# A change to a kernel

A Trainium2 kernel in raw Bass. Each change is traced through the code before it is run; then its result is given, and at the end why.

## The inputs

From the reference program:

~~~python
D_MODEL = 1024
BATCH = 1
SEQ = 1024
DEPTH = 1
DEC_BATCH = 8
DEC_SEQ = 8
PAST_LEN = 8192
PAGE_SIZE = 128
D_MIX = D_MODEL
POOL_WIDTH = D_MIX // 2
POOL_WINDOWS = (2, 4, 8, 16)
N_POOL_GROUPS = len(POOL_WINDOWS)
POOL_GROUP = POOL_WIDTH // N_POOL_GROUPS
POOL_BUF = max(POOL_WINDOWS) - 1
GLA_WIDTH = D_MIX - POOL_WIDTH
GLA_HEADS = 4
GLA_HEAD_V = GLA_WIDTH // GLA_HEADS
GLA_HEAD_K = GLA_HEAD_V // 2
GLA_KEY = GLA_HEADS * GLA_HEAD_K
GLA_GATE_RANK = 16
GLA_GATE_NORM = 16.0
GLA_CHUNK = 64
IN_SIZES = (POOL_WIDTH, GLA_KEY, GLA_KEY, GLA_WIDTH, GLA_GATE_RANK, GLA_WIDTH)
D_IN = sum(IN_SIZES)
D_FF = 2816
N_ADA = 9
EPS = 1e-6
kernel_name = "hymba_pool_gla_macaron_adaln_step"
_drawn_inputs = setup_inputs
def setup_inputs(seed: int = 0) -> dict:
    key = jax.random.key(seed)
    ks = jax.random.split(key, 24)
    def nrm(k, shape, scale=1.0):
        return jax.random.normal(k, shape, jnp.float32) * scale
    return {
        "x_prompt": nrm(ks[0], (BATCH, SEQ, D_MODEL)),
        "x_sample": nrm(ks[1], (DEC_BATCH, DEC_SEQ, D_MODEL)),
        "state_pool": nrm(ks[2], (DEPTH, DEC_BATCH, POOL_BUF, POOL_WIDTH)),
        "state_gla": nrm(ks[3], (DEPTH, DEC_BATCH, GLA_HEADS, GLA_HEAD_K, GLA_HEAD_V), 0.5),
        "c_prompt": nrm(ks[4], (BATCH, D_MODEL)),
        "c_sample": nrm(ks[5], (DEC_BATCH, D_MODEL)),
        "ln_ffn1": 1.0 + nrm(ks[6], (DEPTH, D_MODEL), 0.05),
        "ln_mix": 1.0 + nrm(ks[7], (DEPTH, D_MODEL), 0.05),
        "ln_ffn2": 1.0 + nrm(ks[8], (DEPTH, D_MODEL), 0.05),
        "w_ada": nrm(ks[9], (DEPTH, D_MODEL, N_ADA * D_MODEL), 0.5 * D_MODEL ** -0.5),
        "b_ada": nrm(ks[10], (DEPTH, N_ADA * D_MODEL), 0.01),
        "w_ffn1_up": nrm(ks[11], (DEPTH, D_MODEL, 2 * D_FF), D_MODEL ** -0.5),
        "w_ffn1_down": nrm(ks[12], (DEPTH, D_FF, D_MODEL), D_FF ** -0.5),
        "w_in": nrm(ks[13], (DEPTH, D_MODEL, D_IN), D_MODEL ** -0.5),
        "w_gk2": nrm(ks[14], (DEPTH, GLA_GATE_RANK, GLA_KEY), GLA_GATE_RANK ** -0.5),
        "b_gk2": nrm(ks[15], (DEPTH, GLA_KEY), 0.1),
        "w_pool": nrm(ks[16], (DEPTH, N_POOL_GROUPS, POOL_GROUP, POOL_GROUP), POOL_GROUP ** -0.5),
        "pool_scale": 1.0 + nrm(ks[17], (DEPTH, POOL_WIDTH), 0.1),
        "gla_norm": 1.0 + nrm(ks[18], (DEPTH, GLA_HEAD_V), 0.05),
        "w_out": nrm(ks[19], (DEPTH, D_MIX, D_MODEL), D_MIX ** -0.5),
        "w_ffn2_up": nrm(ks[20], (DEPTH, D_MODEL, 2 * D_FF), D_MODEL ** -0.5),
        "w_ffn2_down": nrm(ks[21], (DEPTH, D_FF, D_MODEL), D_FF ** -0.5),
        "ln_final": 1.0 + nrm(ks[22], (D_MODEL,), 0.05),
    }
def setup_inputs(seed=0):
    import zlib
    import numpy as np
    out = dict(_drawn_inputs(seed))
    spreads = {}
    factors = {'ln_ffn1': 5.772, 'ln_ffn2': 8.0, 'pool_scale': 9.245, 'gla_norm': 25.813}
    for name, (base, spread) in spreads.items():
        noise = np.random.default_rng([zlib.crc32(name.encode()), seed]).standard_normal(out[name].shape)
        drawn = base * np.exp(spread * noise) if base else spread * noise
        out[name] = __import__('jax').numpy.asarray(drawn.astype(out[name].dtype))
    for name, factor in factors.items():
        out[name] = (out[name] * factor).astype(out[name].dtype)
    return out
~~~

## The kernel

This version passes the check below. Parts that the changes do not touch are left out, as marked.

~~~python
from contextlib import ExitStack
import numpy as np
import concourse.bass as bass
from concourse import mybir
F32 = mybir.dt.float32
F32R = mybir.dt.float32r
U32 = mybir.dt.uint32
ALU = mybir.AluOpType
ACT = mybir.ActivationFunctionType
P = 128
D = 1024
KT = D // P
SEQ = 1024
NSEQ, TSEQ = 8, 8
NS = NSEQ * TSEQ
TOK = SEQ + NS
F = 2816
NF = F // P
FB = 2
NB = NF // FB
CH0 = (0, 384, 768)
CHN = (384, 384, 320)
NC = 3
CMAX = 384
LASTP = CHN[2] - NS
HEADS, DK, DV = 4, 64, 128
GC = 64
PW = (2, 4, 8, 16)
HALO = 15
EW = HALO + LASTP + NSEQ * (HALO + TSEQ)
SB = HALO + LASTP
SW = HALO + TSEQ
EPS = 1e-6
NADA = 9
AU = 512
NAU = NADA * D // AU
AU_FIRST = NAU - NB
V_U, V_Q, V_K, V_V, V_GLR, V_OG = 0, 512, 768, 1024, 1536, 1552
PROJ = ([("glr", 0, V_GLR)] + [("k", j, V_K + P * j) for j in range(2)] + [("q", j, V_Q + P * j) for j in range(2)]
        + [("v", j, V_V + P * j) for j in range(4)] + [("og", j, V_OG + P * j) for j in range(4)]
        + [("u", j, V_U + P * j) for j in range(4)])
NPROJ = len(PROJ)
WSTART = 5
UNITS = []
# ... lines 45 to 49 left out
NU = len(UNITS)
_w = [[("p", _c, 3), ("p", _c, 4)] + [("w", _c - 1, _k) for _k in range(7)] for _c in range(NC)]
_p = [("p", 0, _u) for _u in range(10)]
NORMS = {4: (1, _p[:4], _p[5], _p[6:]), 5: (2, _w[1][:4], _w[1][4], _w[1][5:]), 6: (0, _w[2][:4], _w[2][4], _w[2][5:]),
         7: (1, [("w", 1, 7), ("p", 2, 5)], ("p", 2, 7), [("p", 2, _u) for _u in range(8, 12)])}
LAST_NORM = (4, 5, 7)
CORE = {10: "K0", 11: "U0", 12: "O0 K1", 13: "U1 Q0", 14: "O1 K2", 15: "U2 Q1", 16: "O2"}
IDX = {(kind, j): i for i, (kind, j, _) in enumerate(PROJ)}
RING = 3
W_F1, W_MIX, W_F2 = 0, NB * 6, NB * 6 + NU
NWS = 3
NYST = 4
NX = 9
LATE = (0, 3, 6, KT)
PAIRS = (3, 3, 2)
R_BADA, R_LN1, R_LNM, R_LN2, R_BGK, R_PS, R_GN, R_END = 0, 72, 80, 88, 96, 98, 102, 103
C_ID, C_RM, C_RATIO, C_CM, C_SM, C_SEQ, C_SEL, C_END = 0, 128, 576, 636, 700, 764, 772, 782
# ... lines 67 to 80 left out
    def __init__(self, eng, sem):
        self.eng, self.sem, self.n, self.base, self.start = eng, sem, 0, None, 0
    def loop(self, i, per):
        self.base, self.start, self.per = i * per, self.n, per
    def end_loop(self, trips):
        assert self.n - self.start == self.per, (self.n - self.start, self.per)
        self.n = self.start + self.per * trips
        self.base = None
    def __call__(self, ins):
        self.n += 1
        ins.then_inc(self.sem, 1)
        self.eng.wait_ge(self.sem, self.n if self.base is None else self.base + self.n)
def program(nc, i, o):
    es = ExitStack()
    def sem(name):
        return es.enter_context(nc.semaphore(name))
    def sb(name, shape, dt=F32, ctx=es):
        return ctx.enter_context(nc.sbuf_tensor(name, shape, dt))
    with es:
# ... lines 100 to 111 left out
        def tb(k):
            return tmp[:, k * CMAX:(k + 1) * CMAX]
        with ExitStack() as ffn:
            wh = sb("wh", [P, 6, 1024], F32R, ffn)
# ... lines 116 to 129 left out
            ai2 = sb("ai2", [P, AU_FIRST - 4, KT, AU], F32, start)
        with ExitStack() as end:
            yst = sb("yst", [P, NYST, D], F32, end)
        with ExitStack() as mix:
            qs = sb("qs", [P, 2, CMAX], F32, mix)
            ks = sb("ks", [P, 2, CMAX], F32, mix)
            bs = sb("bs", [P, 2, CMAX], F32, mix)
            t1 = sb("t1", [P, 2, CMAX], F32, mix)
            vs = sb("vs", [P, 3, 512], F32, mix)
            og = sb("og", [P, 4, CMAX], F32, mix)
            E = sb("E", [P, 4, EW], F32, mix)
            attS = sb("attS", [P, 4, P], F32, mix)
            S = sb("S", [P, 3, 2, DV], F32, mix)
            S0 = sb("S0", [P, 2, NSEQ, DV], F32, mix)
            mwh = sb("mwh", [P, 2, 1024], F32R, mix)
            mwl = sb("mwl", [P, 2, 1024], F32R, mix)
            kdT = sb("kdT", [P, 2 * P], F32, mix)
            rows = sb("rows", [P, 512], F32, mix)
            TA = sb("TA", [P, EW], F32, mix)
            TB = sb("TB", [P, EW], F32, mix)
            wp = sb("wp", [P, 4, P], F32, mix)
            wg = sb("wg", [16, 2 * P], F32, mix)
            halo = sb("halo", [P, 4, HALO], F32, mix)
            vtmp = sb("vtmp", [P, CMAX], F32, mix)
            bl = sb("bl", [P, 2, 12], F32, mix)
            dec = sb("dec", [P, 2, 12], F32, mix)
        glr = vtmp
        kx = t1[0:NS, :, :].rearrange("p j n -> p (j n)")
        ps = [es.enter_context(nc.psum_tensor(f"bank{b}", [P, 512], F32)) for b in range(8)]
        s_x = [sem(f"x_loaded{k}") for k in range(NX)]; s_ai = [sem(f"first_ada_weights{k}") for k in range(AU_FIRST)]
# ... lines 160 to 164 left out
        s_ada = sem("ada_unit_stored"); s_coef = sem("norm_coefficients")
        s_ws = [sem(f"weight_loaded{k}") for k in range(NWS)]
        s_whi = sem("weight_high"); s_wsp = sem("weight_split")
        s_up = [sem("up_done1"), sem("up_done2")]; s_down = [sem("down_done1"), sem("down_done2")]
        s_silu = [sem("silu1"), sem("silu2")]; s_a = [sem("act_product1"), sem("act_product2")]
        s_ahi = [sem("act_high1"), sem("act_high2")]; s_act = [sem("act_split1"), sem("act_split2")]
        s_xacc = [sem("residual1"), sem("residual2")]
# ... lines 172 to 191 left out
        def sample_rows(g):
            return E[:, g, SB:SB + NSEQ * SW].rearrange("p (s w) -> p s w", w=SW)
        def sample_u(g):
            return sample_rows(g)[:, :, HALO:SW]
        def seqs(ap):
            return ap.rearrange("p (s t) -> p s t", t=TSEQ)
        def norm_bank(q):
            return ps[7] if q >= 3 else ps[4 + q]
        def x_rows(t):
            if t < 3:
                return xin[:, t, :]
            return ws[:, t - 3, :] if t < 6 else tmp[:, D * (t - 6):D * (t - 5)]
        def square(q, k):
            return tb(6 + k % 2) if q < 3 else tb((0, 1, 3, 4)[k % 4])
        def turned(t, a):
            return ps[2 * (t if t < 2 else (t - 2) % 4) + a]
        def cols(w, c0):
            return w[:, c0:c0 + P].rearrange("(k p) n -> p k n", p=P)
        def unit_of(u, by_chunk):
            return (u % FB, u // FB) if by_chunk else divmod(u, NC)
        def block_order(which, last):
            return (0, 1, 2, -1, 3, 4, -2, 5, -3) if which == 0 and last else (0, 1, 2, 3, 4, 5, -1, -2, -3)
        def ada_unit(u):
            return i["w_ada"][:, AU * u:AU * (u + 1)].rearrange("(k p) n -> p k n", p=P)
        @block.sync
        def _(sp):
            sp.dma_start(cst[:, :], i["const"]).then_inc(s_cst, 16)
            for t in range(NX):
# ... lines 220 to 223 left out
            def load_w(n, slot, src):
                if not isinstance(n, int) or n >= NWS:
                    sp.wait_ge(s_wsp, n - NWS + 1)
                sp.dma_start(ws[:, slot, :].rearrange("p (k n) -> p k n", n=P) if len(src.shape) == 3 else ws[:, slot, :],
                             src).then_inc(s_ws[slot], 16)
            def load_ada(n, slot, src):
                if not isinstance(n, int) or n >= 2:
                    sp.wait_ge(s_apc, n - 1)
                sp.dma_start(aws[:, slot, :], src).then_inc(s_aw[slot], 16)
            def ffn_tiles(up, down, base, b, adas=None):
                srcs = []
                for f in range(FB):
# ... lines 236 to 240 left out
                for t, src in enumerate(srcs):
                    load_w(b * 6 + (base + t), (base + t) % NWS, src)
                    if adas == "start" and t == NWS - 1:
                        for u in range(4, AU_FIRST):
                            sp.dma_start(ai2[:, u - 4, :, :], ada_unit(u)).then_inc(s_ai[u], 16)
                        sp.dma_start(o["pool_s"][0, :, 0:HALO - TSEQ, :], i["state_pool"][0, :, TSEQ:HALO, :]).then_inc(s_cp, 16)
                if adas is not None:
                    for k in range(KT):
# ... lines 249 to 254 left out
            for g, (kind, c, u) in enumerate(UNITS):
                if g == NU - 3:
                    sp.wait_ge(m_uc, 1)
                    sp.dma_start(o["pool_p"][0, 0, :, :], rows[0:HALO, :]).then_inc(m_ust, 16)
                    sp.wait_ge(m_uc, 2)
                    sp.dma_start(o["pool_s"][0, :, HALO - TSEQ:HALO, :], rows[NS:2 * NS, :]).then_inc(m_ust, 16)
                    sp.wait_ge(g_s, 16)
                    for j in range(2):
# ... lines 263 to 265 left out
                if g == NWS - 1:
                    sp.wait_ge(s_down[0], 24 * NB)
                    sp.wait_ge(s_act[0], 6 * NB)
                    sp.dma_start(wg[:, :], i["w_gk2"]).then_inc(m_ld, 16)
                    sp.dma_start(wp[:, :, :], i["w_pool"].rearrange("g p n -> p g n")).then_inc(m_ld, 16)
                    sp.dma_start(rows[0:NSEQ * HALO, :], i["state_pool"].rearrange("a b r d -> (a b r) d")).then_inc(m_ld, 16)
                    for j in range(2):
                        sp.dma_start(S0[:, j, :, :], i["state_gla"][0, :, 2 * j:2 * j + 2, :, :]
                                     .rearrange("s h d e -> (h d) s e")).then_inc(m_ld, 16)
            sp.wait_ge(g_s0, NSEQ)
            for j in range(2):
                sp.dma_start(o["gla_s"][0, :, 2 * j:2 * j + 2, :, :].rearrange("s h d e -> (h d) s e"),
                             S0[:, j, :, :]).then_inc(m_st, 16)
            sp.wait_ge(s_down[0], 24 * NB)
            ffn_tiles(i["w_ffn2_up"], i["w_ffn2_down"], W_F2, 0)
            with sp.Fori(1, NB) as b:
# ... lines 282 to 296 left out
        def _(pe):
            def split_product(out, w_hi, w_lo, x_hi, x_lo, depth, x_ready=None):
                for k in range(depth):
                    if x_ready is not None:
                        pe.wait_ge(n_lo, x_ready + k + 1)
                    for a, (l, r) in enumerate(((w_hi, x_hi), (w_hi, x_lo), (w_lo, x_hi))):
                        mm = pe.matmul(out, l(k), r(k), start=(k == 0 and a == 0), stop=(k == depth - 1 and a == 2))
                return mm
            def ada_rows(bank, k, w):
                q = k % 4
                return pe.matmul(bank[32 * q:32 * q + 32, :], csT[:, k, :], w, start=(k < 4), stop=(k >= 4))
            def ada_piece(n, k, slot):
                pe.wait_ge(s_aw[slot], n * 64 + 16 * (k // 2 + 1))
                ada_rows(ps[7], k, aws[:, slot, :]).then_inc(s_apc, 1)
            def ada_select(bank):
                for a in range(4):
                    mm = pe.matmul(bank[:, 10 * a:10 * a + 10], aev[:, P * a:P * (a + 1)], cst[:, C_SEL:C_SEL + 10],
                                   start=True, stop=True)
                mm.then_inc(s_asel, 1)
            def ones_sum(q, n):
                pe.wait_ge(n_add, KT * (q + 1))
                if q >= 4:
                    pe.wait_ge(n_v, q)
                pe.matmul(norm_bank(q)[:, 0:n], ones[:, :], tb(2)[:, 0:n], start=True, stop=True).then_inc(n_ss, 1)
            def ffn(which, base, b, q0, adas, first, last):
                whi = lambda s: (lambda k: wh[:, s, P * k:P * (k + 1)])
                wlo = lambda s: (lambda k: wl[:, s, P * k:P * (k + 1)])
                by_chunk = first or (which == 0 and last)
                def up(u):
                    f, c = unit_of(u, by_chunk)
                    sl = slice(CH0[c], CH0[c] + CHN[c])
                    if first and f == 0:
                        pe.wait_ge(n_lo, KT * (q0 + c + 1))
                    if c == 0:
                        pe.wait_ge(s_wsp, b * 6 + (base + 2 * f + 2))
                    if first and which == 1 and u == 1:
                        pe.wait_ge(m_x, KT * NC)
                        pe.wait_ge(g_s0, NSEQ)
                    if not (first and u < 2):
                        pe.wait_ge(s_a[which], b * 6 + (u - 1))
                    for half in range(2):
                        bank = ps[2 * (u % 2) + half][:, 0:CHN[c]]
                        s = 2 * f + half
                        mm = split_product(bank, whi(s), wlo(s), lambda k: hh[:, k, sl], lambda k: hl[:, k, sl], KT)
                    mm.then_inc(s_up[which], 1)
                    if first and which == 1 and u == 0:
                        ones_sum(q0 + 2, CHN[2])
                    if adas:
                        if u < 4:
                            if u == 0:
                                pe.wait_ge(s_ada, b + AU_FIRST)
                            ada_piece(b, 2 * u, 0)
                            ada_piece(b, 2 * u + 1, 1)
                def down(c):
                    if c == 0:
                        pe.wait_ge(s_wsp, b * 6 + (base + 6))
                    sl = slice(CH0[c], CH0[c] + CHN[c])
                    pe.wait_ge(s_act[which], b * 6 + (2 * c + 2 if which == 0 and last else 4 + c))
                    for m in range(KT):
                        n = KT * c + m
                        if not (first and n < 3):
                            pe.wait_ge(s_xacc[which], b * 24 + (n - 2))
                        split_product(ps[4 + n % 3][:, 0:CHN[c]], lambda k: wh[:, 4 + k, P * m:P * (m + 1)],
                                      lambda k: wl[:, 4 + k, P * m:P * (m + 1)], lambda k: ah[:, k, sl],
                                      lambda k: al[:, k, sl], FB).then_inc(s_down[which], 1)
                        if which == 1 and last and n == 20:
                            final_turn(2)
                        if which == 0 and last and n == 11:
                            pe.wait_ge(s_aevc, NAU)
                            ada_select(ps[7])
                        if which == 0 and last and n == 15:
                            pe.wait_ge(s_ada, NAU)
                            ones_sum(3, CHN[0])
                    if adas and c == 0 and not last:
                        pe.wait_ge(s_aevc, b + (AU_FIRST + 1))
                        ada_select(ps[7])
                    if which == 1 and last and c == 1:
                        final_turn(0)
                        final_turn(1)
                for what in block_order(which, last):
                    if what >= 0:
                        up(what)
                    else:
                        down(-1 - what)
            def final_turn(t):
                w = P if t < 8 else NS
                if t < 2:
                    pe.wait_ge(s_a[1], 6 * NB)
                elif t < 4:
                    pe.wait_ge(s_fo, t - 1)
                elif t >= 6:
                    pe.wait_ge(s_fo, t - 3)
                if t >= 4:
                    pe.wait_ge(s_xacc[1], 24 * NB)
                pe.wait_ge(s_xacc[1], 24 * (NB - 1) + KT * (t // 3 + 1))
                for k in range(KT):
                    mm = pe.transpose(turned(t, k // 4)[0:w, P * (k % 4):P * (k % 4 + 1)], xT[:, k, P * t:P * t + w], ident)
# ... lines 394 to 414 left out
            for u in range(AU_FIRST + 1):
                if u:
                    pe.wait_ge(s_aevc, u)
                    if u >= 2:
                        pe.wait_ge(s_ada, u - 1)
                    ada_select(ps[2])
                if u < AU_FIRST:
# ... lines 422 to 431 left out
            ffn(0, W_F1, NB - 1, 0, True, False, True)
            pe.wait_ge(s_ada, NAU)
            def unit(g):
                kind, c, u = UNITS[g]
# ... lines 436 to 446 left out
            def turn_v(c, h):
                pe.wait_ge(m_ev, NPROJ * c + IDX["v", h] + 1)
                v = 4 * c + h
                if v >= 2:
                    pe.wait_ge(m_vc, v - 1)
                if h < 2:
                    pe.wait_ge(m_gkr, 2 * (c + 1))
                for t in range(PAIRS[c] + (c == 2)):
                    w = NS if c == 2 and t == 2 else P
                    mm = pe.transpose(ps[5 + h % 2][0:w, P * t:P * (t + 1)], vtmp[:, P * t:P * t + w], ident)
                mm.then_inc(m_vt, 1)
# ... lines 458 to 474 left out
            def update(c, p):
                t = 3 * c + p
                pe.wait_ge(g_am, t + 1)
                pe.wait_ge(m_vc, 4 * (c + 1))
                for a in range(2):
                    for h in range(HEADS):
                        mm = pe.matmul(ps[3 + a][DK * (h % 2):DK * (h % 2) + DK, P * (1 + h // 2):P * (2 + h // 2)],
                                       kdT[GC * a:GC * (a + 1), DK * h:DK * (h + 1)],
                                       vs[GC * a:GC * (a + 1), p, DV * h:DV * (h + 1)], start=True, stop=True)
                    mm.then_inc(g_u, 1)
# ... lines 485 to 509 left out
            def square_sum(c, p):
                t = 3 * c + p
                w = NS if t == 8 else P
                pe.wait_ge(g_sq, t + 1)
                pe.wait_ge(n_v, LAST_NORM[c] + 1)
                if t:
                    pe.wait_ge(g_f, t)
                if c == 2:
                    pe.wait_ge(m_bufc, 1)
                pe.matmul(ps[7][:, 0:4 * w], ones[:, :], tmp[:, 0:4 * w], start=True, stop=True).then_inc(g_ss, 1)
# ... lines 520 to 545 left out
            def sample_update(s):
                pe.wait_ge(g_kx, s + 1)
                if s >= 2:
                    pe.wait_ge(g_s0, s - 1)
                else:
                    pe.wait_ge(m_zs, 12)
                for h in range(HEADS):
                    mm = pe.matmul(ps[3 + s % 2][DK * (h % 2):DK * (h % 2) + DK, P * (h // 2):P * (h // 2 + 1)],
                                   kx[:, 256 * (s % 2) + DK * h:256 * (s % 2) + DK * (h + 1)],
                                   vs[0:NS, 2, DV * h:DV * (h + 1)], start=True, stop=True)
                mm.then_inc(g_su, 1)
            for g, (kind, c, u) in enumerate(UNITS):
# ... lines 558 to 576 left out
                if u == 3:
                    if c == 0:
                        pe.wait_ge(m_ld, 16 * 5)
                        pe.wait_ge(s_xacc[0], 24 * NB)
                    else:
                        pe.wait_ge(g_w, 3 * c)
# ... lines 583 to 589 left out
                if c == 2 and u == 11:
                    pe.wait_ge(n_v, 8)
                    for k in range(4):
                        mm = pe.transpose(ps[7][:, 120 * k:120 * (k + 1)], rows[0:120, P * k:P * (k + 1)],
# ... lines 594 to 613 left out
        def _(act):
            step = Steps(act, s_acts)
            def split_hi(n, slot, dst):
                if isinstance(n, int):
                    act.wait_ge(s_ws[slot], 16 * (n // NWS + 1))
                else:
                    act.wait_ge(s_ws[slot], n[0] * 32 + 16 * (n[1] // NWS + 1))
                act.activation(dst, ws[:, slot, :], ACT.Copy).then_inc(s_whi, 1)
            def norm_squares(q, c, k_from=0, k_to=KT):
                n = CHN[c]
                for k in range(k_from, k_to):
                    depth = 2 if q < 3 else 4
                    if k >= depth or 0 < q < 3:
                        act.wait_ge(n_add, KT * q + k - depth + 1)
                    elif q:
                        act.wait_ge(n_lo, KT * q)
                    act.activation(square(q, k)[:, 0:n], xT[:, k, CH0[c]:CH0[c] + n], ACT.Square).then_inc(n_sq, 1)
            def norm_rsqrt(q, c):
                n = CHN[c]
                act.wait_ge(n_ss, q + 1)
                if 0 < q < 3:
                    act.wait_ge(n_v, q)
                act.activation(tb(0)[:, 0:n], norm_bank(q)[:, 0:n], ACT.Ln, scale=1.0 / D, bias=EPS).then_inc(n_ln, 1)
                act.wait_ge(n_ln, q + 1)
                act.activation(tb(1)[:, 0:n], tb(0)[:, 0:n], ACT.Exp, scale=-0.5).then_inc(n_y, 1)
            def norm_high(q, c, k_from, k_to):
                n = CHN[c]
                sh = ada[:, (0, 3 * KT, 6 * KT)[q // 3]:(KT, 4 * KT, 7 * KT)[q // 3], :]
                m = n if c < 2 else LASTP
                for k in range(k_from, k_to):
                    act.wait_ge(n_yk, KT * q + k + 1)
                    ins = act.activation(hh[:, k, CH0[c]:CH0[c] + m], tb(3 + k % 2)[:, 0:m], ACT.Identity, bias=sh[:, k, 0:1])
                    if c == 2:
                        ins = act.activation(hh[:, k, SEQ:TOK], tb(3 + k % 2)[:, m:n], ACT.Copy)
                    ins.then_inc(n_hi, 1)
            def norm(q, c):
                norm_squares(q, c)
                norm_rsqrt(q, c)
                norm_high(q, c, 0, KT)
            def ffn(which, base, b, first, last):
                for u in range(3 * FB):
                    f, c = unit_of(u, first or (which == 0 and last))
                    n = CHN[c]
                    act.wait_ge(s_up[which], b * 6 + (u + 1))
                    if not (first and u == 0):
                        act.wait_ge(s_a[which], b * 6 + u)
                    act.activation(tb(6)[:, 0:n], ps[2 * (u % 2)][:, 0:n], ACT.Silu).then_inc(s_silu[which], 1)
                    act.wait_ge(s_a[which], b * 6 + (u + 1))
                    act.activation(ah[:, f, CH0[c]:CH0[c] + n], tb(7)[:, 0:n], ACT.Copy).then_inc(s_ahi[which], 1)
                    if u == 0:
                        if not first:
                            act.wait_ge(s_down[which], b * 24)
                        for t in (4, 5):
                            split_hi((b, base + t) if not isinstance(b, int) else b * 6 + base + t, t % 3, wh[:, t, :])
                    if first and u == 0:
                        norm_rsqrt(6 * which + 2, 2)
                    if first and u < 3:
                        norm_high(6 * which + 2, 2, LATE[u], LATE[u + 1])
                    if last and which == 0 and u == 3:
                        act.wait_ge(s_xacc[0], 24 * (NB - 1) + KT)
                        norm_squares(3, 0)
                    if last and which == 0 and u == 4:
                        norm_rsqrt(3, 0)
                        norm_high(3, 0, 0, 2)
                    if u == (4 if first else 3) and not last:
                        for t in (0, 1):
                            split_hi((b, base + 6 + t) if not isinstance(b, int) else b * 6 + base + 6 + t, t % 3, wh[:, t, :])
                if not last:
                    for t in (2, 3):
                        split_hi((b, base + 6 + t) if not isinstance(b, int) else b * 6 + base + 6 + t, t % 3, wh[:, t, :])
# ... lines 684 to 703 left out
            norm_high(1, 1, 0, KT)
            act.wait_ge(n_add, 3 * KT)
            ffn(0, W_F1, 0, True, False)
            with act.Fori(1, NB - 1) as b:
                ffn(0, W_F1, b, False, False)
            ffn(0, W_F1, NB - 1, False, True)
            norm_high(3, 0, 2, KT)
            act.wait_ge(s_down[0], 24 * NB)
            split_hi(W_MIX, W_MIX % NWS, mwh[:, 0, :])
            split_hi(W_MIX + 1, (W_MIX + 1) % NWS, mwh[:, 1, :])
            def core_squares(c, p):
                t = 3 * c + p
                w = NS if t == 8 else P
                act.wait_ge(g_o, t + 1)
                if p == 0:
                    act.wait_ge(n_lo, KT * (LAST_NORM[c] + 1))
                else:
                    act.wait_ge(g_ss, t)
                for a in range(2):
                    ins = act.activation(tmp[:, 2 * w * a:2 * w * (a + 1)].rearrange("p (j n) -> p j n", j=2),
                                         ps[5 + a][:, 0:2 * P].rearrange("p (j n) -> p j n", j=2)[:, :, 0:w], ACT.Square)
                ins.then_inc(g_sq, 1)
            def core_rsqrt(c, p):
                t = 3 * c + p
                w = NS if t == 8 else P
                act.wait_ge(g_ss, t + 1)
                if t:
                    act.wait_ge(g_y, t)
                    act.wait_ge(g_f, t)
                act.activation(tmp[:, 512:512 + 4 * w], ps[7][:, 0:4 * w], ACT.Ln, scale=1.0 / DV, bias=EPS).then_inc(g_ln, 1)
                act.wait_ge(g_ln, t + 1)
                act.activation(tmp[:, 1024:1024 + 4 * w], tmp[:, 512:512 + 4 * w], ACT.Exp, scale=-0.5).then_inc(g_y, 1)
            def after(c, g):
                sl = slice(CH0[c], CH0[c] + CHN[c])
                act.wait_ge(m_z, 4 * c + g + 1)
                act.activation(hh[:, g, sl], ps[3 + g % 2][:, 0:CHN[c]], ACT.Copy, scale=vec[:, R_PS + g:R_PS + g + 1]).then_inc(m_zh, 1)
                if g == 0:
                    core_rsqrt(c, 2)
                if g == 2:
                    act.wait_ge(g_f, 3 * c + 3)
                    act.activation(hh[:, 4:8, sl], og[:, :, 0:CHN[c]], ACT.Copy).then_inc(g_hi, 1)
            for g, (kind, c, u) in enumerate(UNITS):
                if (kind, c, u) == ("w", 2, 0):
                    for k in range(4):
                        after(2, k)
                n = CHN[c]
                act.wait_ge(m_unit, g + 1)
                if g + 2 < NU:
                    split_hi(W_MIX + g + 2, (W_MIX + g + 2) % NWS, mwh[:, g % 2, :])
                elif g + 2 == NU:
                    act.wait_ge(m_ust, 32)
                    act.wait_ge(g_s0, NSEQ)
                    act.wait_ge(m_st, 64)
                    for t in range(4):
                        split_hi(W_F2 + t, (W_F2 + t) % NWS, wh[:, t, :])
                if kind == "p":
                    name, j, _ = PROJ[u]
                    bank = ps[g % RING]
                    if name == "glr":
                        if c:
                            act.wait_ge(m_vt, 4 * c)
# ... lines 765 to 769 left out
                    elif name == "v":
                        if j == 0:
                            act.wait_ge(m_gk, 2 * (c + 1))
                        else:
                            act.wait_ge(m_vt, 4 * c + j)
                        act.activation(vtmp[:, 0:n], bank[:, 0:n], ACT.Copy).then_inc(m_ev, 1)
                    elif name == "u":
                        m = n if c < 2 else LASTP
# ... lines 778 to 789 left out
                for q, (nc_, s_sq, s_sum, s_hi) in NORMS.items():
                    if (kind, c, u) in s_sq:
                        k, per = s_sq.index((kind, c, u)), KT // len(s_sq)
                        if k == 0:
                            if q < 6:
                                act.wait_ge(s_xacc[0], 24 * (NB - 1) + KT * (nc_ + 1))
                            else:
                                act.wait_ge(m_x, KT * (nc_ + 1))
# ... lines 798 to 844 left out
        def _(gp):
            gp.memset(csT[:, :, :], 0.0).then_inc(s_cs, 1)
            gp.memset(ones[:, :], 1.0).then_inc(s_ones, 1)
            def norm(q, c):
                n = CHN[c]
                if q:
                    gp.wait_ge(n_ss, q)
                for k in range(KT):
                    gp.wait_ge(n_sq, KT * q + k + 1)
                    if k == 0:
                        gp.tensor_copy(tb(2)[:, 0:n], square(q, 0)[:, 0:n]).then_inc(n_add, 1)
                    else:
                        gp.wait_ge(n_add, KT * q + k)
                        gp.tensor_tensor(tb(2)[:, 0:n], tb(2)[:, 0:n], square(q, k)[:, 0:n], ALU.add).then_inc(n_add, 1)
# ... lines 859 to 867 left out
            for c in range(NC):
# ... lines 869 to 871 left out
                W = HALO + m if c < 2 else EW
# ... lines 873 to 894 left out
        def _(dve):
            step = Steps(dve, s_dve)
            def norm_coef(q, scale_vec, row):
                step(dve.scalar_tensor_tensor(out=coef[:, q, :, :], in0=ada[:, scale_vec * KT:(scale_vec + 1) * KT, :], scalar=1.0,
                                              in1=vec[:, row:row + KT].unsqueeze(2).broadcast_to([P, KT, 9]), op0=ALU.add, op1=ALU.mult))
            def half_gain(v):
                a = ada[:, v * KT:(v + 1) * KT, :]
                step(dve.tensor_scalar(a, a, 0.5, None, ALU.mult))
            def split_lo(n, slot, dst, high):
                dve.wait_ge(s_whi, n + 1)
                dve.tensor_tensor(dst, ws[:, slot, :], high.bitcast(F32), ALU.subtract).then_inc(s_wsp, 1)
            def norm(q, c, part):
                n = CHN[c]
                m = n if c < 2 else LASTP
                k0 = (0, 3 * KT, 6 * KT)[q // 3]
                sh, co = ada[:, k0:k0 + KT, :], coef[:, q // 3, :, :]
                v, t3, R = tb(3)[:, 0:n], tb(4)[:, 0:n], tb(5)[:, 0:n]
                if part == 0:
                    norm_factor(q, n, v, t3, R)
                    return
                def scaled(k):
                    yb = tb(3 + k % 2)
                    ins = dve.scalar_tensor_tensor(out=yb[:, 0:m], in0=xT[:, k, CH0[c]:CH0[c] + m], scalar=co[:, k, 0:1],
                                                   in1=R[:, 0:m], op0=ALU.mult, op1=ALU.mult)
                    if c == 2:
                        step(dve.tensor_tensor(yb[:, m:n], xT[:, k, SEQ:TOK], R[:, m:n], ALU.mult))
                        step(dve.tensor_tensor(seqs(yb[:, m:n]), seqs(yb[:, m:n]),
                                               co[:, k, 1:9].unsqueeze(2).broadcast_to([P, NSEQ, TSEQ]), ALU.mult))
                        ins = dve.tensor_tensor(seqs(yb[:, m:n]), seqs(yb[:, m:n]),
                                                sh[:, k, 1:9].unsqueeze(2).broadcast_to([P, NSEQ, TSEQ]), ALU.add)
                    ins.then_inc(n_yk, 1)
                if part == 1:
                    scaled(0)
                    return
                k = part - 2
                if k + 1 < KT:
                    if k:
                        dve.wait_ge(n_lo, KT * q + k)
                    scaled(k + 1)
                yb = tb(3 + k % 2)
                dve.wait_ge(n_hi, KT * q + k + 1)
                ins = dve.scalar_tensor_tensor(out=hl[:, k, CH0[c]:CH0[c] + m], in0=yb[:, 0:m], scalar=sh[:, k, 0:1],
                                               in1=hh[:, k, CH0[c]:CH0[c] + m].bitcast(F32), op0=ALU.add, op1=ALU.subtract)
                if c == 2:
                    ins = dve.tensor_tensor(hl[:, k, SEQ:TOK], yb[:, m:n], hh[:, k, SEQ:TOK].bitcast(F32), ALU.subtract)
                ins.then_inc(n_lo, 1)
            def norm_all(q, c):
                for part in range(10):
                    norm(q, c, part)
            def norm_factor(q, n, v, t3, R):
                dve.wait_ge(n_ln, q + 1)
                if q:
                    dve.wait_ge(n_lo, KT * q)
                y = tb(1)[:, 0:n]
                dve.tensor_scalar(v, norm_bank(q)[:, 0:n], 1.0 / D, EPS, ALU.mult, ALU.add)
                dve.wait_ge(n_y, q + 1)
                step(dve.tensor_tensor(t3, y, y, ALU.mult))
                step(dve.scalar_tensor_tensor(out=t3, in0=t3, scalar=-0.5, in1=v, op0=ALU.mult, op1=ALU.mult))
                dve.scalar_tensor_tensor(out=R, in0=t3, scalar=1.5, in1=y, op0=ALU.add, op1=ALU.mult).then_inc(n_v, 1)
                dve.wait_ge(n_v, q + 1)
            def add_residual(bank, k, c, gain, done):
                m = CHN[c] if c < 2 else LASTP
                xs = xT[:, k, CH0[c]:CH0[c] + m]
                ins = dve.scalar_tensor_tensor(out=xs, in0=bank[:, 0:m], scalar=ada[:, gain + k, 0:1], in1=xs, op0=ALU.mult, op1=ALU.add)
                if c == 2:
                    t = tb(7)[:, NS * (k % 2):NS * (k % 2 + 1)]
                    step(dve.tensor_tensor(seqs(t), seqs(bank[:, m:m + NS]),
                                           ada[:, gain + k, 1:9].unsqueeze(2).broadcast_to([P, NSEQ, TSEQ]), ALU.mult))
                    ins = dve.tensor_tensor(xT[:, k, SEQ:TOK], xT[:, k, SEQ:TOK], t, ALU.add)
                ins.then_inc(done, 1)
            def ada_sums(bank):
                dve.tensor_copy(aev[:, :], bank[:, :]).then_inc(s_aevc, 1)
            def ada_store(n, bank):
                dve.wait_ge(s_asel, n + 1)
                dve.tensor_tensor(ada[:, bass.ds(n * 4, 4), :], bank[:, 0:40].rearrange("p (a s) -> p a s", s=10)[:, :, 0:9],
                                  vec[:, bass.ds(n * 4, 4)].unsqueeze(2).broadcast_to([P, 4, 9]), ALU.add).then_inc(s_ada, 1)
            def ffn(which, base, b, gain, first, last, adas):
                if not first:
                    dve.wait_ge(s_xacc[which], b * 24)
                by_chunk = first or (which == 0 and last)
                def up(u):
                    f, c = unit_of(u, by_chunk)
                    n = CHN[c]
                    dve.wait_ge(s_silu[which], b * 6 + (u + 1))
                    if not (first and u == 0):
                        dve.wait_ge(s_act[which], b * 6 + u)
                    dve.tensor_tensor(tb(7)[:, 0:n], tb(6)[:, 0:n], ps[2 * (u % 2) + 1][:, 0:n], ALU.mult).then_inc(s_a[which], 1)
                    dve.wait_ge(s_ahi[which], b * 6 + (u + 1))
                    dve.tensor_tensor(al[:, f, CH0[c]:CH0[c] + n], tb(7)[:, 0:n], ah[:, f, CH0[c]:CH0[c] + n].bitcast(F32),
                                      ALU.subtract).then_inc(s_act[which], 1)
                    if u == 0:
                        for t in (4, 5):
                            split_lo(b * 6 + (base + t), t % 3, wl[:, t, :], wh[:, t, :])
                    if first and u < 3:
                        for part in range(LATE[u] + 2 * (u > 0), LATE[u + 1] + 2):
                            norm(6 * which + 2, 2, part)
                    if u == (4 if first else 3) and not last:
                        for t in (0, 1):
                            split_lo(b * 6 + (base + 6 + t), t % 3, wl[:, t, :], wh[:, t, :])
                    if u == 4 and adas:
                        dve.wait_ge(s_apc, b * KT + KT)
                        ada_sums(ps[7])
                def down(c):
                    for k in range(KT):
                        n = KT * c + k
                        dve.wait_ge(s_down[which], b * 24 + (n + 1))
                        add_residual(ps[4 + n % 3], k, c, gain, s_xacc[which])
                        if not last and n in (3, 6):
                            t = n // 3 + 1
                            split_lo(b * 6 + (base + 6 + t), t % 3, wl[:, t, :], wh[:, t, :])
                        if last and which == 0 and 16 <= n < 22:
                            norm(3, 0, n - 12)
                        if last and which == 0 and n == 23:
                            split_lo(W_MIX, W_MIX % NWS, mwl[:, 0, :], mwh[:, 0, :])
                        if last and which == 1 and n in (17, 20, 23):
                            final((n - 17) // 3)
                        if adas and n == (11 if last else KT - 1):
                            ada_store(b + AU_FIRST, ps[7])
                    if adas and last and c == 1:
                        dve.wait_ge(s_ada, NAU)
                        norm_coef(1, 4, R_LNM)
                        norm_coef(2, 7, R_LN2)
                        half_gain(8)
                        dve.wait_ge(s_xacc[0], 24 * (NB - 1) + KT)
                        for part in range(4):
                            norm(3, 0, part)
                for what in block_order(which, last):
                    if what >= 0:
                        up(what)
                    else:
                        down(-1 - what)
            def final(t):
# ... lines 1027 to 1041 left out
                ins.then_inc(s_fo, 1)
            def ffn_all(which, base, gain, adas):
                ffn(which, base, 0, gain, True, False, adas)
                with dve.Fori(1, NB - 1) as b:
                    step.loop(b - 1, KT)
                    ffn(which, base, b, gain, False, False, adas)
                step.end_loop(NB - 2)
                ffn(which, base, NB - 1, gain, False, True, adas)
# ... lines 1050 to 1082 left out
            def gated(c, p):
                t = 3 * c + p
                w = NS if t == 8 else P
                dve.wait_ge(g_sq, t + 1)
                dve.wait_ge(m_ev, NPROJ * c + IDX["og", 3] + 1)
                for h2 in range(2):
                    gate = og[:, h2:4:2, P * p:P * p + w]
                    ins = dve.scalar_tensor_tensor(out=gate, in0=ps[5 + h2][:, 0:2 * P].rearrange("p (j n) -> p j n", j=2)[:, :, 0:w],
                                                   scalar=vec[:, R_GN:R_GN + 1], in1=gate, op0=ALU.mult, op1=ALU.mult)
                ins.then_inc(g_w, 1)
# ... lines 1093 to 1112 left out
            def chunks(tensor, c, a):
                n = CHN[c]
                m = n if c < 2 else LASTP
                if a == 0:
                    return tensor[:, :, 0:m].rearrange("p j (c t) -> p j c t", t=GC)
                return tensor[:, :, m:n].rearrange("p j (c t) -> p j c t", t=TSEQ)
# ... lines 1119 to 1141 left out
            def pooled(c, g):
                m = CHN[c] if c < 2 else LASTP
                dve.wait_ge(m_win, 4 * c + g + 1)
                W = HALO + m if c < 2 else EW
                T = (TA, TB)[g % 2]
                dve.scalar_tensor_tensor(out=E[:, g, HALO:W], in0=T[:, HALO:W], scalar=1.0 / PW[g], in1=E[:, g, HALO:W],
                                         op0=ALU.mult, op1=ALU.subtract).then_inc(m_p, 1)
# ... lines 1149 to 1167 left out
            def sample_keys(s):
                if s >= 2:
                    dve.wait_ge(g_su, s - 1)
                dve.tensor_scalar(kx[:, 256 * (s % 2):256 * (s % 2 + 1)], kdT[0:NS, :],
                                  cst[0:NS, C_SEQ + s:C_SEQ + s + 1], None, ALU.mult).then_inc(g_kx, 1)
            def sample_state(s):
                dve.wait_ge(g_su, s + 1)
                for j in range(2):
                    ins = dve.scalar_tensor_tensor(out=S0[:, j, s, :], in0=S0[:, j, s, :], scalar=dec[:, j, 4 + s:5 + s],
                                                   in1=ps[3 + s % 2][:, P * j:P * (j + 1)], op0=ALU.mult, op1=ALU.add)
                ins.then_inc(g_s0, 1)
# ... lines 1179 to 1290 left out
_INS = ("x_prompt", "x_sample", "state_pool", "state_gla", "c_prompt", "c_sample", "ln_ffn1", "ln_mix", "ln_ffn2", "w_ada", "b_ada",
        "w_ffn1_up", "w_ffn1_down", "w_in", "w_gk2", "b_gk2", "w_pool", "pool_scale", "gla_norm", "w_out", "w_ffn2_up",
        "w_ffn2_down", "ln_final")
_LAYER = ("w_ada", "w_ffn1_up", "w_ffn1_down", "w_in", "w_gk2", "w_pool", "w_out", "w_ffn2_up", "w_ffn2_down")
_OUTS = (("y_p", (1, SEQ, D)), ("y_s", (NSEQ, TSEQ, D)), ("pool_p", (1, 1, HALO, 512)), ("gla_p", (1, 1, HEADS, DK, DV)),
         ("pool_s", (1, NSEQ, HALO, 512)), ("gla_s", (1, NSEQ, HEADS, DK, DV)))
def kernel(**inputs):
# ... lines 1298 to 1301 left out
    for name in _INS + ("const",):
# ... lines 1303 to 1306 left out
        i[name] = nc.dram_tensor(f"in_{name}", a.shape, F32, kind="ExternalInput").ap()
    for name, shape in _OUTS:
        o[name] = nc.dram_tensor(f"out_{name}", shape, F32, kind="ExternalOutput").ap()
# ... lines 1310 to 1313 left out
~~~

## The check

Each version is built for the chip and then run in the instruction-level simulator with its race detector on. The run must end, and the outputs must be finite and agree with the reference within bounds. A version can fail by a data race, a semaphore race, a deadlock, NaN or inf, wrong values, a read of memory that it has not written, or a refusal by the build. The simulator fills memory that was never written with NaN and refuses most reads of bytes that still belong to an earlier tile. The race detector takes semaphore waits and drains, with what follows from them, as order. Queue order serves between TensorE's matmuls and transposes, except in the row-tile case below; on another engine it does not order a compute instruction's write after an earlier compute instruction's read, whatever the distance. It also counts as data races, when nothing orders them, two engines on one PSUM bank and 32-partition quadrant, reads included; two matmuls from different row tiles of one tiling mode into one bank and quadrant; and two Pool instructions in which different Q7 cores both read or both write the same 16 partitions, the cores being counted from each operand's start partition. A wait on an engine's compute instruction covers its earlier compute instructions. Most reads of SBUF or PSUM bytes last written under another tensor's name are refused, padding included.

## Change 1, to the kernel above

~~~diff
--- before.py
+++ after.py
@@ -133,24 +133,26 @@
         with ExitStack() as mix:
             qs = sb("qs", [P, 2, CMAX], F32, mix)
             ks = sb("ks", [P, 2, CMAX], F32, mix)
+            vtmp = sb("vtmp", [P, CMAX], F32, mix)
+            halo = sb("halo", [P, 4, HALO], F32, mix)
+            sb("gap1", [P, 68], F32, mix)
+            mwh = sb("mwh", [P, 2, 1024], F32R, mix)
+            S0 = sb("S0", [P, 2, NSEQ, DV], F32, mix)
+            E = sb("E", [P, 4, EW], F32, mix)
+            sb("gap2", [P, 228], F32, mix)
+            mwl = sb("mwl", [P, 2, 1024], F32R, mix)
             bs = sb("bs", [P, 2, CMAX], F32, mix)
             t1 = sb("t1", [P, 2, CMAX], F32, mix)
             vs = sb("vs", [P, 3, 512], F32, mix)
             og = sb("og", [P, 4, CMAX], F32, mix)
-            E = sb("E", [P, 4, EW], F32, mix)
             attS = sb("attS", [P, 4, P], F32, mix)
             S = sb("S", [P, 3, 2, DV], F32, mix)
-            S0 = sb("S0", [P, 2, NSEQ, DV], F32, mix)
-            mwh = sb("mwh", [P, 2, 1024], F32R, mix)
-            mwl = sb("mwl", [P, 2, 1024], F32R, mix)
             kdT = sb("kdT", [P, 2 * P], F32, mix)
             rows = sb("rows", [P, 512], F32, mix)
             TA = sb("TA", [P, EW], F32, mix)
             TB = sb("TB", [P, EW], F32, mix)
             wp = sb("wp", [P, 4, P], F32, mix)
             wg = sb("wg", [16, 2 * P], F32, mix)
-            halo = sb("halo", [P, 4, HALO], F32, mix)
-            vtmp = sb("vtmp", [P, CMAX], F32, mix)
             bl = sb("bl", [P, 2, 12], F32, mix)
             dec = sb("dec", [P, 2, 12], F32, mix)
         glr = vtmp
@@ -196,7 +198,7 @@
         def seqs(ap):
             return ap.rearrange("p (s t) -> p s t", t=TSEQ)
         def norm_bank(q):
-            return ps[7] if q >= 3 else ps[4 + q]
+            return ps[5] if q == 3 else ps[7] if q > 3 else ps[4 + q]
         def x_rows(t):
             if t < 3:
                 return xin[:, t, :]
@@ -210,7 +212,7 @@
         def unit_of(u, by_chunk):
             return (u % FB, u // FB) if by_chunk else divmod(u, NC)
         def block_order(which, last):
-            return (0, 1, 2, -1, 3, 4, -2, 5, -3) if which == 0 and last else (0, 1, 2, 3, 4, 5, -1, -2, -3)
+            return (0, 1, 2, -1, 3, 4, 5, -2, -3) if which == 0 and last else (0, 1, 2, 3, 4, 5, -1, -2, -3)
         def ada_unit(u):
             return i["w_ada"][:, AU * u:AU * (u + 1)].rearrange("(k p) n -> p k n", p=P)
         @block.sync
@@ -339,8 +341,11 @@
                         s = 2 * f + half
                         mm = split_product(bank, whi(s), wlo(s), lambda k: hh[:, k, sl], lambda k: hl[:, k, sl], KT)
                     mm.then_inc(s_up[which], 1)
-                    if first and which == 1 and u == 0:
+                    if first and which == 1 and u == 1:
                         ones_sum(q0 + 2, CHN[2])
+                    if last and which == 0 and u == 4:
+                        pe.wait_ge(s_xacc[0], 24 * (NB - 1) + KT)
+                        ones_sum(3, CHN[0])
                     if adas:
                         if u < 4:
                             if u == 0:
@@ -352,6 +357,8 @@
                         pe.wait_ge(s_wsp, b * 6 + (base + 6))
                     sl = slice(CH0[c], CH0[c] + CHN[c])
                     pe.wait_ge(s_act[which], b * 6 + (2 * c + 2 if which == 0 and last else 4 + c))
+                    if which == 0 and last and c == 1:
+                        pe.wait_ge(n_v, 4)
                     for m in range(KT):
                         n = KT * c + m
                         if not (first and n < 3):
@@ -364,9 +371,6 @@
                         if which == 0 and last and n == 11:
                             pe.wait_ge(s_aevc, NAU)
                             ada_select(ps[7])
-                        if which == 0 and last and n == 15:
-                            pe.wait_ge(s_ada, NAU)
-                            ones_sum(3, CHN[0])
                     if adas and c == 0 and not last:
                         pe.wait_ge(s_aevc, b + (AU_FIRST + 1))
                         ada_select(ps[7])
@@ -665,16 +669,17 @@
                             act.wait_ge(s_down[which], b * 24)
                         for t in (4, 5):
                             split_hi((b, base + t) if not isinstance(b, int) else b * 6 + base + t, t % 3, wh[:, t, :])
-                    if first and u == 0:
+                    v = u - which
+                    if first and v == 0:
                         norm_rsqrt(6 * which + 2, 2)
-                    if first and u < 3:
-                        norm_high(6 * which + 2, 2, LATE[u], LATE[u + 1])
+                    if first and 0 <= v < 3:
+                        norm_high(6 * which + 2, 2, LATE[v], LATE[v + 1])
                     if last and which == 0 and u == 3:
                         act.wait_ge(s_xacc[0], 24 * (NB - 1) + KT)
                         norm_squares(3, 0)
                     if last and which == 0 and u == 4:
                         norm_rsqrt(3, 0)
-                        norm_high(3, 0, 0, 2)
+                        norm_high(3, 0, 0, 4)
                     if u == (4 if first else 3) and not last:
                         for t in (0, 1):
                             split_hi((b, base + 6 + t) if not isinstance(b, int) else b * 6 + base + 6 + t, t % 3, wh[:, t, :])
@@ -707,8 +712,8 @@
             with act.Fori(1, NB - 1) as b:
                 ffn(0, W_F1, b, False, False)
             ffn(0, W_F1, NB - 1, False, True)
-            norm_high(3, 0, 2, KT)
-            act.wait_ge(s_down[0], 24 * NB)
+            norm_high(3, 0, 4, KT)
+            act.wait_ge(s_up[0], 6 * NB)
             split_hi(W_MIX, W_MIX % NWS, mwh[:, 0, :])
             split_hi(W_MIX + 1, (W_MIX + 1) % NWS, mwh[:, 1, :])
             def core_squares(c, p):
@@ -751,11 +756,14 @@
                 if g + 2 < NU:
                     split_hi(W_MIX + g + 2, (W_MIX + g + 2) % NWS, mwh[:, g % 2, :])
                 elif g + 2 == NU:
+                    for t in (0, 1):
+                        split_hi(W_F2 + t, (W_F2 + t) % NWS, wh[:, t, :])
+                else:
+                    for t in (2, 3):
+                        split_hi(W_F2 + t, (W_F2 + t) % NWS, wh[:, t, :])
                     act.wait_ge(m_ust, 32)
                     act.wait_ge(g_s0, NSEQ)
                     act.wait_ge(m_st, 64)
-                    for t in range(4):
-                        split_hi(W_F2 + t, (W_F2 + t) % NWS, wh[:, t, :])
                 if kind == "p":
                     name, j, _ = PROJ[u]
                     bank = ps[g % RING]
@@ -985,15 +993,21 @@
                     if u == 0:
                         for t in (4, 5):
                             split_lo(b * 6 + (base + t), t % 3, wl[:, t, :], wh[:, t, :])
-                    if first and u < 3:
-                        for part in range(LATE[u] + 2 * (u > 0), LATE[u + 1] + 2):
+                    v = u - which
+                    if first and 0 <= v < 3:
+                        for part in range(LATE[v] + 2 * (v > 0), LATE[v + 1] + 2):
                             norm(6 * which + 2, 2, part)
+                    if last and which == 0 and u == 4:
+                        for part in range(6):
+                            norm(3, 0, part)
                     if u == (4 if first else 3) and not last:
                         for t in (0, 1):
                             split_lo(b * 6 + (base + 6 + t), t % 3, wl[:, t, :], wh[:, t, :])
                     if u == 4 and adas:
                         dve.wait_ge(s_apc, b * KT + KT)
                         ada_sums(ps[7])
+                    if u == 3 and adas and last:
+                        norm_coef(1, 4, R_LNM)
                 def down(c):
                     for k in range(KT):
                         n = KT * c + k
@@ -1002,8 +1016,8 @@
                         if not last and n in (3, 6):
                             t = n // 3 + 1
                             split_lo(b * 6 + (base + 6 + t), t % 3, wl[:, t, :], wh[:, t, :])
-                        if last and which == 0 and 16 <= n < 22:
-                            norm(3, 0, n - 12)
+                        if last and which == 0 and 8 <= n < 16 and n % 2:
+                            norm(3, 0, 6 + (n - 9) // 2)
                         if last and which == 0 and n == 23:
                             split_lo(W_MIX, W_MIX % NWS, mwl[:, 0, :], mwh[:, 0, :])
                         if last and which == 1 and n in (17, 20, 23):
@@ -1012,12 +1026,8 @@
                             ada_store(b + AU_FIRST, ps[7])
                     if adas and last and c == 1:
                         dve.wait_ge(s_ada, NAU)
-                        norm_coef(1, 4, R_LNM)
                         norm_coef(2, 7, R_LN2)
                         half_gain(8)
-                        dve.wait_ge(s_xacc[0], 24 * (NB - 1) + KT)
-                        for part in range(4):
-                            norm(3, 0, part)
                 for what in block_order(which, last):
                     if what >= 0:
                         up(what)
~~~

### Trace

**1. The hunks in order.**
- Mix layout: vtmp, halo, gap1, mwh, S0, E, gap2, mwl now follow qs and ks; bs and the rest follow.
- `norm_bank(3)` goes from ps[7] to ps[5].
- `block_order` of the last ffn1 block: up(5) now precedes down(1).
- PE: `ones_sum(8)` goes from u=0 to u=1 of ffn2. `ones_sum(3)` goes from n=15 to after up(4), with an s_xacc wait; down(1) gains a wait for n_v 4; the s_ada wait goes.
- ACT: norm 8 shifts by `which`; `norm_high(3)` splits 0-4 and 4-8; the mwh splits wait for s_up, not s_down; the W_F2 splits are divided between units NU-2 and NU-1.
- DVE: norm 8 shifts; norm 3 parts 0-5 go to u=4 and parts 6-9 to n=9,11,13,15; `norm_coef(1)` goes to u=3; an s_xacc wait goes.

**2. Layout in words per partition.** qs 0-768, ks to 1536, vtmp to 1920, halo (60) to 1980, gap1 (68) to 2048. mwh is 2048-4096, S0 (2·8·128) to 6144. EW = 15+256+184 = 455, so E takes 1820 to 7964, gap2 (228) to 8192, mwl to 10240. `wh` is 6·1024 words, so, packed without padding, mwh covers wh slots 2-3 and S0 covers slots 4-5. If wl follows wh, E is on wl 0-1 and mwl on wl 2-3. The line that allocates wl is left out. The gap sizes fit this packing exactly.

**3. Does the early mwh write hit a live reader?** ACT now waits `s_up[0], 6 * NB`. That covers all reads of wh slots 0-3 by up; PE waited on s_wsp before them, so DVE's split reads are covered too. down(2) reads `wh[:, 4 + k, ...]`, outside mwh. The mwl write at n=23 follows `s_whi`, hence the same s_up. S0 is loaded only after `s_down[0], 24 * NB`. ws slot reuse: tile 66 needs s_wsp 64 and tile 67 needs 65, both supplied by t=4,5 at u=0 of b=10. Closed for the printed accesses.

**4. Last ffn1 block, b=10, by chunk.** Units are (f,c) = (0,0),(1,0),(0,1),(1,1),(0,2),(1,2). PE runs 0,1,2,down0,3,4,ones_sum(3),5,down1,down2. down(1) needs s_act 64, products of u=0..3; down(2) needs 66. Both f halves of each chunk are ready.

**5. Can ones_sum(3) deadlock?** ACT at u=3 waits s_xacc 248, which DVE supplies in down(0), before its up(3). ACT then squares 8 tiles; gp adds and n_add reaches 32. PE passes s_xacc 248 and n_add 32 and writes ps[5]. ACT at u=4 needs s_up 65, given by up(4) before ones_sum, then n_ss 4. DVE at u=4 gets n_ln 4, then n_y, and raises n_v to 4. PE's up(5) needs s_a 64, already there. down(1) passes n_v 4. No cycle.

**6. Does ps[5] collide?** down(0) uses ps[5] at n=1,4,7, evacuated by s_xacc 248. Its next user is n=10, after n_v 4. DVE reads the bank only after n_ln, so after ACT's Ln. up(5) uses ps[2] and ps[3]. A wait by bank is what the Trainium skill's PSUM page asks for, and each handover has one.

**7. Norm 3 parts by hand.** At u=4 part 0 makes R; part 1 gives n_yk 25; part 2 makes yk 26 and waits n_hi 25; part 5 makes yk 29 and waits n_hi 28. ACT's `norm_high(3, 0, 0, 4)` supplies exactly 25-28. Part 6 at n=9 waits n_hi 29, supplied by `norm_high(3, 0, 4, KT)` after ACT's u=5, which needs only DVE's up(5). Part 9 at n=15 closes n_lo at 32. hh and hl of columns 0-383 were last read by up(0) and up(1), long done by s_up 65. From part 3 on, norm 3 reuses tb(3) and tb(4) only behind n_lo.

**8. Was the removed DVE s_xacc wait needed?** `scaled` reads xT that DVE itself wrote in down(0). DVE waits n_ln 4; ACT issued that Ln after its own s_xacc 248 wait. The order follows transitively.

**9. Is coef computed from finished ada rows?** Vector 4 is rows 32-39, units 8-9. AU_FIRST = 18-11 = 7, so unit 9 is stored at b=2. Block 10 starts with `s_xacc` 240, whose incrementing instructions follow that store on DVE. Only unit 17 (rows 68-71) remains, and `half_gain(8)` still waits `s_ada, NAU`. The moved steps are outside the Fori body, so `step.per` stays KT.

**10. ps[7] without the removed s_ada wait.** ada_sums runs at u=4 after the norm parts; PE's select at n=11 waits s_aevc 18; DVE stores at n=11. The next norm bank use of ps[7] is ones_sum(4), after `pe.wait_ge(s_ada, NAU)`. This is ordered.

**11. Norm 8, ffn2.** ones_sum follows up(1); ACT and DVE run thirds at u=1,2,3. The first reader is up(4), f=0, c=2, which waits n_lo 72; DVE's u=3 needs only up(3). No wait points forward. n_ss 9 does not hold up u=0 any more.

**12. W_F2 splits.** At NU-2, m_unit NU-1 precedes writes to wh 0-1, over qs, ks, vtmp and halo. The w units consume the finished core output, so their PE completion follows those uses as far as printed. At NU-1, m_unit NU precedes writes to wh 2-3, over both mwh slots; DVE's wl 2-3 write follows s_whi. S0 is overwritten at ffn2 u=0, after g_s0 8 and m_st 64. bs, t1 (and kx) are past 10240 and are overwritten after g_s0 too. Unit NU-1 needs the bank of NU-4 and a split ACT made at NU-3, so ACT's two-stage split shows no cycle. DVE's own split lines there are left out.

**13. Initial clears.** The gp lines that clear halo and S are left out. S moves to 15360-16128, and its gate against down(2) is not visible. No fault follows from the printed lines.

**14. Weighing.** The printed waits close every moved access. The riskiest is ACT's mwh write during down(1) and down(2), closed by `act.wait_ge(s_up[0], 6 * NB)` with mwh placed on slots 2-3. Remaining doubt is in the unseen allocation and clears, where a data race would be the likely form. The forecast is a pass.

Verdict before the run: it passes the check (chance of passing: 75 in 100).

### Result

The version failed with a data race.

~~~text
RaceCondition: Single-core race (core 0)
WRITE(mwh) without proper synchronization with prior op READ(wh) which is PE instruction #5007, but this WRITE is only synchronized with PE instructions through #4993.
Prior Instruction I-2202 :  PE Matmult out=[dt.float32@bank5_set:[[512, 128], [1, 320]]] in=[dt.float32r@al_set+768:[[2176, 128], [1, 320]], dt.float32r@wh_set+4096:[[6144, 128], [1, 128]]] start_tensor_calc=False stop_tensor_calc=False tile_size=(128, 128) tile_position=(0, 0) 
Current Instruction I-6739 : ACT Activation wait:S[weight_loaded1]>=368 out=[dt.float32r@mwh_set+1024:[[2048, 128], [1, 1024]]] in=[dt.float32@ws_set+1024:[[3072, 128], [1, 1024]], 0, 1, 0] func=ActivationFunctionType.Copy  update:S[weight_high]++1
~~~

## Trying a fix

The write is ACT's `split_hi(W_MIX + 1, ...)` into mwh slot 1: tile 67, hence weight_loaded1>=368. PE #5007 is the second matmul of `down(2)`, m=0, reading `wh` slot 4 from word 4096. ACT is covered only through #4993, `down(1)`'s m=5, via n_yk 32 at n=13. `s_up` never covers `down(2)`, so mwh must end by word 4096.
Step 2 assumed unpadded packing. Likely each tensor rounds up to 32 bytes: halo's 60 words take 64 and gap1's 68 take 72, so mwh is 2056-4104. The line `sb("gap1", [P, 68], F32, mix)` set it off. gap2 repeats the slip: E takes 1824 and 228 takes 232. Gaps of 64 and 224 restore 2048 and 8192, keeping the early split; waiting for `s_down` would undo it.

~~~diff
--- before.py
+++ after.py
@@ -136,9 +136,9 @@
             vtmp = sb("vtmp", [P, CMAX], F32, mix)
             halo = sb("halo", [P, 4, HALO], F32, mix)
-            sb("gap1", [P, 68], F32, mix)
+            sb("gap1", [P, 64], F32, mix)
             mwh = sb("mwh", [P, 2, 1024], F32R, mix)
             S0 = sb("S0", [P, 2, NSEQ, DV], F32, mix)
             E = sb("E", [P, 4, EW], F32, mix)
-            sb("gap2", [P, 228], F32, mix)
+            sb("gap2", [P, 224], F32, mix)
             mwl = sb("mwl", [P, 2, 1024], F32R, mix)
             bs = sb("bs", [P, 2, CMAX], F32, mix)
~~~

With 32-, 64- or 128-byte rounding, halo and gap1 take 128 words and E and gap2 take 2048. mwh then covers exactly `wh` slots 2-3, S0 slots 4-5, and mwl likely `wl` slots 2-3. `down(2)` reads none of mwh. Space shrinks, and no wait or count changes. The remaining risk is a fault later in the run: left-out clears of S and halo, or the divided W_F2 splits. That risk is moderate, so a pass is likely. Chance of passing: 83 in 100.

The patched version passed the check.

The run confirms that the two gap sizes cure the fault: `mwh` no longer reaches what `down(2)` reads. The 32-byte granule stays inferred, and the gap2 line was not tested alone; the place of `mwl` on `wl` slots rests on a left-out line. No order is added and nothing of the change is given up. Restoring `s_down` before the splits would also order this write, losing the early split; that was not run. The patched version was not run on a chip.

## Why change 1 failed

A tensor laid over another's bytes needs an order against every access that still touches them, and the check's race detector accepts semaphore waits and drains, with what follows from them. In the kernel before the change, `act.wait_ge(s_down[0], 24 * NB)` gave it. The Trainium skill's architecture overview says engines synchronize only through semaphores, so a chip could read overwritten down weights (not run).

The trace in hindsight. Step 2 went wrong. It set the condition "so, packed without padding, mwh covers wh slots 2-3" and then took "The gap sizes fit this packing exactly" as proof of it. The sum was never repeated with rounding, though 240 and 272 bytes are not multiples of 32, and the check itself speaks of padding. The neighbouring read `wh[:, 4 + k, ...]` starts where `mwh` was meant to end, so there was no slack.

Step 3 then declared that read "outside mwh" and closed the race. It had picked the right write, reader and weakened wait; for this race only the boundary was false. Its sentence on `ws` slot reuse also slips, without harm: s_wsp 64 comes from tile 63, which is split in block 9's down(0), and 65 from tile 64, the t=4 split of b=10, so t=4 and t=5 do not supply both. Step 14 repeated the closure.

With 32-byte rounding, `mwl` also starts at 8208 rather than step 2's 8192, and the starts past 10240 in steps 12 and 13 move by 16 words. `S0` covers 4104 to 6152, so if `wl` follows `wh`, its last 8 words lie in wl slot 0, and step 12's claim that S0 is overwritten at ffn2 u=0 likely fails for them. The `mwl` write at n=23 still follows DVE's wait for every down product, so that shift does not cause this message. In the patched version both starts return to step 2's figures.

To carry over. When a weaker semaphore wait relies on one tensor overlaying chosen slots of another, recompute both edges with each allocation, gaps included, rounded up to the allocator's granule. If a boundary moves even a few words into a slot still being read, the weaker wait no longer covers the write.
